# A change to a kernel

A Trainium2 kernel in Tile. Each change is traced through the code before it is run; then its result is given, and at the end why.

## The inputs

From the reference program:

~~~python
D_MODEL = 1024
BATCH = 1
SEQ = 1024
DEPTH = 1
PLE_DIM = 256
POOL_GROUPS = 4
POOL_WIDTH = D_MODEL // 2
POOL_GROUP_DIM = POOL_WIDTH // POOL_GROUPS
POOL_WINDOWS = (2, 4, 8, 16)
MAX_WINDOW = 16
LRU_WIDTH = D_MODEL
LRU_HEADS = 8
LRU_HEAD_DIM = LRU_WIDTH // LRU_HEADS
CONV_WIDTH = 4
LRU_C = 8.0
N_BRANCHES = 2
D_FF = ((8 * D_MODEL // 3 + 255) // 256) * 256
RMS_EPS = 1e-6
IN_COLS = POOL_WIDTH + 2 * LRU_WIDTH + N_BRANCHES * D_MODEL
kernel_name = "hybrid_pool_rglru_gated_block"
_drawn_inputs = setup_inputs
def setup_inputs(seed: int = 0) -> dict:
    key = jax.random.key(seed)
    ks = jax.random.split(key, 32)
    f32 = jnp.float32
    nrm = lambda k, shape, fan_in: jax.random.normal(k, shape, f32) * (fan_in ** -0.5)
    gain = lambda k, shape: 1.0 + 0.02 * jax.random.normal(k, shape, f32)
    small = lambda k, shape: 0.02 * jax.random.normal(k, shape, f32)
    u = jax.random.uniform(ks[14], (DEPTH, LRU_WIDTH), f32, 0.9, 0.999)
    s = u ** (1.0 / LRU_C)
    lru_lambda = jnp.log(s) - jnp.log1p(-s)
    return {
        "x": jax.random.normal(ks[0], (BATCH, SEQ, D_MODEL), f32),
        "p": jax.random.normal(ks[1], (DEPTH, BATCH, SEQ, PLE_DIM), f32),
        "norm1_g": gain(ks[2], (DEPTH, D_MODEL)),
        "w_in": nrm(ks[3], (DEPTH, D_MODEL, IN_COLS), D_MODEL),
        "b_gate": small(ks[4], (DEPTH, N_BRANCHES, D_MODEL)),
        "pool_w": nrm(ks[5], (DEPTH, POOL_GROUPS, POOL_GROUP_DIM, POOL_GROUP_DIM), POOL_GROUP_DIM),
        "pool_scale": 1.0 + 0.1 * jax.random.normal(ks[6], (DEPTH, POOL_WIDTH), f32),
        "pool_proj": nrm(ks[7], (DEPTH, POOL_WIDTH, D_MODEL), POOL_WIDTH),
        "conv_w": nrm(ks[8], (DEPTH, CONV_WIDTH, LRU_WIDTH), CONV_WIDTH),
        "conv_b": small(ks[9], (DEPTH, LRU_WIDTH)),
        "w_rg": nrm(ks[10], (DEPTH, LRU_HEADS, LRU_HEAD_DIM, LRU_HEAD_DIM), LRU_HEAD_DIM),
        "b_rg": small(ks[11], (DEPTH, LRU_HEADS, LRU_HEAD_DIM)),
        "w_ig": nrm(ks[12], (DEPTH, LRU_HEADS, LRU_HEAD_DIM, LRU_HEAD_DIM), LRU_HEAD_DIM),
        "b_ig": small(ks[13], (DEPTH, LRU_HEADS, LRU_HEAD_DIM)),
        "lru_lambda": lru_lambda,
        "lru_proj": nrm(ks[15], (DEPTH, LRU_WIDTH, D_MODEL), LRU_WIDTH),
        "w_out": nrm(ks[16], (DEPTH, D_MODEL, D_MODEL), D_MODEL),
        "norm2_g": gain(ks[17], (DEPTH, D_MODEL)),
        "w_ffn_in": nrm(ks[18], (DEPTH, D_MODEL, 2 * D_FF), D_MODEL),
        "w_ffn_out": nrm(ks[19], (DEPTH, D_FF, D_MODEL), D_FF),
        "ple_norm_g": gain(ks[20], (DEPTH, D_MODEL)),
        "w_ple_gate": nrm(ks[21], (DEPTH, D_MODEL, D_MODEL), D_MODEL),
        "w_ple_proj": nrm(ks[22], (DEPTH, PLE_DIM, D_MODEL), PLE_DIM),
        "final_g": gain(ks[23], (D_MODEL,)),
    }
def setup_inputs(seed=0):
    import zlib
    import numpy as np
    out = dict(_drawn_inputs(seed))
    spreads = {}
    factors = {'norm1_g': 5.045,
     'b_gate': 8.0,
     'b_rg': 8.0,
     'b_ig': 8.0,
     'norm2_g': 4.582,
     'ple_norm_g': 8.0,
     'final_g': 2.904}
    for name, (base, spread) in spreads.items():
        noise = np.random.default_rng([zlib.crc32(name.encode()), seed]).standard_normal(out[name].shape)
        drawn = base * np.exp(spread * noise) if base else spread * noise
        out[name] = __import__('jax').numpy.asarray(drawn.astype(out[name].dtype))
    for name, factor in factors.items():
        out[name] = (out[name] * factor).astype(out[name].dtype)
    return out
~~~

## The kernel

This version passes the check below.

~~~python
from contextlib import ExitStack
import concourse.bass as bass
import concourse.tile as tile
from concourse import mybir
from concourse._compat import with_exitstack
F32 = mybir.dt.float32
F32R = mybir.dt.float32r
AF = mybir.ActivationFunctionType
ALU = mybir.AluOpType
ET = mybir.EngineType
P = 128
D = 1024
T = 1024
H = 512
KD = D // P
DFF = 2816
NJ = DFF // P
PLE = 256
KP = PLE // P
NG = 4
NH = 8
EPS = 1e-6
LRU_C = 8.0
WSLOT = KD * P
NHOLD = 4
HOOK = 0
FILL = 1
SPLIT = 512
FF_BLOCKS = ((0, 6), (6, 12), (12, 17), (17, 22))
C_G1, C_BG, C_PS, C_CW, C_CB, C_BR, C_BI, C_LAM, C_G2, C_G3, C_GF = (
    0, 8, 24, 28, 60, 68, 76, 84, 92, 100, 108)
NCONST = 116
@with_exitstack
def hybrid_block(ctx: ExitStack, tc: tile.TileContext, xT, pT, vec, w_in, w_rgig, w_pool,
                 w_pproj, w_lru, w_out, w_fin, w_fout, w_pg, w_pp, outT):
    nc = tc.nc
    act, dve, pool, pe = nc.scalar, nc.vector, nc.gpsimd, nc.tensor
    cp = ctx.enter_context(tc.tile_pool(name="cp", bufs=1))
    wp = ctx.enter_context(tc.tile_pool(name="wp", bufs=1))
    ap_ = ctx.enter_context(tc.tile_pool(name="ap", bufs=1))
    pp = ctx.enter_context(tc.tile_pool(name="pp", bufs=4, space=bass.MemoryType.PSUM))
    ctx.enter_context(tc.manual_schedule(engines={ET.PE, ET.SP, ET.DVE, ET.Activation, ET.Pool}))
    NA = 43
    def at(name, dt=F32):
        return ap_.tile([P, T], dt, name=name, tag="a", bufs=NA)
    def ps():
        return pp.tile([P, T], F32, name="ps", tag="ps")
    cv = cp.tile([P, NCONST], F32, name="cv")
    mean = cp.tile([P, 1], F32, name="mean")
    pool.memset(mean, 1.0 / D)
    ones = cp.tile([P, P], F32, name="ones")
    pool.memset(ones, 1.0)
    ident = cp.tile([P, P], F32, name="ident")
    pool.memset(ident, 1.0)
    pool.affine_select(ident, ident, pattern=[[-1, P]], compare_op=ALU.is_equal, fill=0.0, base=0,
                       channel_multiplier=1)
    icnt = cp.tile([P, 16], F32, name="icnt")
    for t in range(16):
        pool.memset(icnt[:, t:t + 1], 1.0 / (t + 1))
    def col(base, i):
        return cv[:, base + i:base + i + 1]
    def split_l(dst, x, h):
        dve.tensor_tensor(dst, x, h.bitcast(F32), ALU.subtract)
    def split(x, name):
        h = at(name + "h", F32R)
        lo = at(name + "l", F32R)
        act.copy(h, x)
        split_l(lo, x, h)
        return h, lo
    def split_scaled(x, scale, name):
        h = at(name + "h", F32R)
        lo = at(name + "l", F32R)
        act.activation(h, x, AF.Copy, scale=scale)
        dve.scalar_tensor_tensor(lo, x, scale, h.bitcast(F32), ALU.mult, ALU.subtract)
        return h, lo
    held = {("pg", m): None for m in range(KD - NHOLD, KD)}
    held.update({("pp", m): "pp" for m in range(KD - NHOLD, KD)})
    packs = {}
    order = []
    ready = {}
    state = {"next": 0}
    def load_next():
        key, src, kk = order[state["next"]]
        state["next"] += 1
        n = kk * P
        raw = wp.tile([P, WSLOT], F32, name="wr", tag="wr", bufs=2)
        if key in held:
            if held[key] is None or held[key] not in packs:
                packs[held[key]] = at("hwh", F32R), at("hwl", F32R)
            wh, wl = packs[held[key]]
            if held[key] is not None:
                o = key[1] % NHOLD * n
                wh, wl = wh[:, o:o + n], wl[:, o:o + n]
        else:
            wh = wp.tile([P, WSLOT], F32R, name="wh", tag="wh", bufs=3)
            wl = wp.tile([P, WSLOT], F32R, name="wl", tag="wl", bufs=3)
        nc.sync.dma_start(raw[:, :n], src)
        act.copy(wh[:, :n], raw[:, :n])
        split_l(wl[:, :n], raw[:, :n], wh[:, :n])
        ready[key] = (wh, wl)
    def weights(key):
        while key not in ready:
            load_next()
        ahead = 2
        idx = next(i for i, o in enumerate(order) if o[0] == key)
        while state["next"] < len(order) and state["next"] <= idx + ahead:
            load_next()
        return ready.pop(key)
    def mm(out, w, xs, k0=0, t0=0, t1=T, hook=None):
        wh, wl = w
        n = len(xs)
        for k, (xh, xl) in enumerate(xs):
            if hook is not None and k == hook[0]:
                hook[1]()
            c = (k0 + k) * P
            a, b = wh[:, c:c + P], wl[:, c:c + P]
            for wt, xt, first, last in ((a, xh, k == 0, False), (a, xl, False, False),
                                        (b, xh, False, k == n - 1)):
                for s in range(t0, t1, H):
                    e = min(s + H, t1)
                    pe.matmul(out[:, s - t0:e - t0], wt, xt[:, s:e], start=first, stop=last)
    def add_square(x, ss, first, name):
        if first:
            act.activation(ss, x, AF.Square)
        else:
            sq = at("sq" + name)
            act.activation(sq, x, AF.Square)
            dve.tensor_add(ss, ss, sq)
    class Rstd:
        def __init__(self, ss, t0=0, t1=T):
            self.ss, self.t0, self.t1, self.n = ss, t0, t1, (t1 - t0) // P
        def sums(self):
            n = self.n
            self.ps = m = ps()
            for i in range(n):
                t = self.t0 + i * P
                pe.matmul(m[:, i:i + 1], self.ss[:, t:t + P], mean, start=True, stop=True)
            sm = cp.tile([P, 3, 8], F32, name="sm", tag="sm", bufs=2)
            v, r, t = (sm[:, i, :n] for i in range(3))
            dve.tensor_scalar(v, m[:, :n], EPS, None, ALU.add)
            act.activation(t, v, AF.Sqrt)
            dve.reciprocal(r, t)
            dve.tensor_mul(t, r, r)
            dve.tensor_mul(t, t, v)
            dve.tensor_scalar(t, t, -0.5, 1.5, ALU.mult, ALU.add)
            dve.tensor_mul(r, r, t)
            self.diag = at("diag")
            dve.tensor_tensor(
                self.diag[:, :n * P].rearrange("p (n x) -> p n x", n=n),
                ident.rearrange("p (o x) -> p o x", o=1).broadcast_to([P, n, P]),
                r.rearrange("p (n o) -> p n o", o=1).broadcast_to([P, n, P]), ALU.mult)
        def spread(self, keep=True):
            n = self.n * P
            for c in range(0, n, H):
                e = min(c + H, n)
                pe.matmul(self.ps[:, c:e], ones, self.diag[:, c:e], start=True, stop=True)
            if not keep:
                return self.ps[:, :n]
            rep = at("rstd")
            act.copy(rep[:, self.t0:self.t1], self.ps[:, :n])
            return rep
    ZP, ZL, ZG, ZS = 0, 4, 12, 20
    for c in range(NH):
        order.append((("in", ZG + c), w_in[ZG + c], KD))
        if c + 2 < NH:
            order.append((("in", ZL + c + 2), w_in[ZL + c + 2], KD))
        order.append((("rgig", c), w_rgig[c], 2))
    order += [(("in", ZS + 8), w_in[ZS + 8], KD), (("in", ZS + 9), w_in[ZS + 9], KD)]
    for m in range(KD):
        order.append((("lru", m), w_lru[m], KD))
        if m + 2 < KD:
            order.append((("in", ZS + 8 + m + 2), w_in[ZS + 8 + m + 2], KD))
    order += [(("in", ZP + g), w_in[ZP + g], KD) for g in reversed(range(NG))]
    order += [(("in", ZS), w_in[ZS], KD), (("pool", 0), w_pool, NG), (("in", ZS + 1), w_in[ZS + 1], KD)]
    for m in range(KD):
        order.append((("pproj", m), w_pproj[m], NG))
        if m + 2 < KD:
            order.append((("in", ZS + m + 2), w_in[ZS + m + 2], KD))
    order += [(("out", m), w_out[m], KD) for m in range(KD)]
    ff_seq = []
    for b, (j0, j1) in enumerate(FF_BLOCKS):
        for j in range(j0, j1):
            if not (b > 0 and j == j0):
                ff_seq.append(("g", j))
            ff_seq.append(("u", j))
        if b + 1 < len(FF_BLOCKS):
            ff_seq.append(("g", j1))
        ff_seq += [("o", b, m) for m in range(KD)]
    for it in ff_seq:
        if it[0] == "g":
            order.append((it, w_fin[it[1]], KD))
        elif it[0] == "u":
            order.append((it, w_fin[NJ + it[1]], KD))
        else:
            j0, j1 = FF_BLOCKS[it[1]]
            order.append((it, w_fout[it[2], :, j0 * P:j1 * P], j1 - j0))
    for m in range(KD):
        order += [(("pg", m), w_pg[m], KD), (("pp", m), w_pp[m], KP)]
    ss = at("ss1")
    xs, xks, w01 = [], [], []
    for c in (0, 1):
        w01.append([wp.tile([P, WSLOT], dt, name=nm, tag=nm, bufs=nb)
                    for nm, dt, nb in (("wr", F32, 2), ("wh", F32R, 3), ("wl", F32R, 3))])
    for k in range(KD):
        xks.append(at("x"))
    halves = [(c, a) for a in (0, WSLOT // 2) for c in (0, 1)]
    def load_half(c, a, queue):
        s = slice(a, a + WSLOT // 2)
        queue.dma_start(w01[c][0][:, s], w_in[ZL + c][:, s])
    def split_half(c, a):
        raw, wh, wl = (t[:, a:a + WSLOT // 2] for t in w01[c])
        act.copy(wh, raw)
        split_l(wl, raw, wh)
    nc.sync.dma_start(xks[0][:, :H], xT[0][:, :H])
    load_half(0, 0, act)
    nc.sync.dma_start(cv, vec)
    nc.sync.dma_start(xks[0][:, H:], xT[0][:, H:])
    load_half(1, 0, act)
    nc.sync.dma_start(xks[1], xT[1])
    for c in (0, 1):
        load_half(c, WSLOT // 2, nc.sync)
    for k in range(2, KD):
        nc.sync.dma_start(xks[k], xT[k])
    split_half(0, 0)
    for k in range(KD):
        xs.append(split_scaled(xks[k], col(C_G1, k), "xg"))
        if k == 0:
            split_half(1, 0)
        elif k == 1:
            split_half(0, WSLOT // 2)
            split_half(1, WSLOT // 2)
        if k > 1:
            add_square(xks[k - 2], ss, k == 2, "1")
    for k in (KD - 2, KD - 1):
        add_square(xks[k], ss, False, "1")
    lam = cv[:, C_LAM:C_LAM + NH]
    sc = cp.tile([P, 8, NH], F32, name="sc")
    e_, d_, s_, s2, acc, mx, nsp, psp = (sc[:, i, :] for i in range(8))
    act.activation(e_, lam, AF.Abs)
    act.activation(e_, e_, AF.Exp, scale=-1.0)
    dve.tensor_scalar(d_, e_, 2.0, None, ALU.add)
    dve.reciprocal(d_, d_)
    dve.tensor_mul(s_, e_, d_)
    dve.tensor_mul(s2, s_, s_)
    dve.tensor_scalar(acc, s2, 1.0 / 17, 1.0 / 15, ALU.mult, ALU.add)
    for q in (13, 11, 9, 7, 5, 3, 1):
        dve.tensor_mul(acc, acc, s2)
        dve.tensor_scalar(acc, acc, 1.0 / q, None, ALU.add)
    dve.tensor_mul(acc, acc, s_)
    dve.tensor_scalar(mx, lam, -1.0, 0.0, ALU.mult, ALU.max)
    dve.scalar_tensor_tensor(acc, acc, 2.0, mx, ALU.mult, ALU.add)
    dve.tensor_scalar(nsp, acc, -LRU_C, None, ALU.mult)
    dve.tensor_scalar(psp, acc, LRU_C, None, ALU.mult)
    def z_of(key):
        z = ps()
        mm(z, weights(key), xs)
        return z
    zl_ps = {}
    for c in (0, 1):
        zl_ps[c] = ps()
    for k in range(KD):
        xh, xl = xs[k]
        for c in (0, 1):
            _, wh, wl = w01[c]
            a, b = wh[:, k * P:(k + 1) * P], wl[:, k * P:(k + 1) * P]
            for wt, xt, first, last in ((a, xh, k == 0, False), (a, xl, False, False),
                                        (b, xh, False, k == KD - 1)):
                for s in (0, H):
                    pe.matmul(zl_ps[c][:, s:s + H], wt, xt[:, s:s + H], start=first, stop=last)
    def conv_first(c):
        z = at("zl")
        dve.tensor_mul(z, zl_ps.pop(c), rstd1)
        xc = at("xc")
        act.activation(xc, z, AF.Identity, scale=col(C_CW, 3 * NH + c), bias=col(C_CB, c))
        return z, xc
    def conv_taps(c, z, xc):
        for j in (2, 1, 0):
            d = 3 - j
            dve.scalar_tensor_tensor(xc[:, d:], z[:, :T - d], col(C_CW, j * NH + c), xc[:, d:],
                                     ALU.mult, ALU.add)
    def gates(c, pr, pi):
        r, ig, th, q = at("r"), at("ig"), at("th"), at("q")
        act.activation(r, pr, AF.Sigmoid, bias=col(C_BR, c))
        act.activation(ig, pi, AF.Sigmoid, bias=col(C_BI, c))
        act.activation(th, r, AF.Tanh, scale=psp[:, c:c + 1])
        act.activation(r, r, AF.Exp, scale=nsp[:, c:c + 1])
        act.activation(q, r, AF.Square)
        return r, ig, th, q
    ys = []
    gls = {}
    xcs = {}
    chain = None
    def slot_a(c, product):
        nonlocal chain
        product()
        nxt = c + 1 if c + 1 < NH else None
        if nxt is not None:
            z, xcn = conv_first(nxt)
        if chain is not None:
            r, ig, th, q = gates(c - 1, *chain)
            xc = xcs.pop(c - 1)[0]
        if nxt is not None:
            conv_taps(nxt, z, xcn)
        if chain is not None:
            dve.tensor_mul(ig, ig, xc)
            dve.scalar_tensor_tensor(th, q, 1.0, th, ALU.add, ALU.mult)
            dve.tensor_scalar(th, th, 0.0, None, ALU.max)
            chain = (r, ig, th)
        if nxt is not None:
            xcs[nxt] = (xcn, split(xcn, "xc"))
    def slot_b(c, product, evacuate):
        nonlocal chain
        product()
        if chain is not None:
            r, ig, th = chain
            act.activation(th, th, AF.Sqrt)
            pool.memset(th[:, 0:1], 1.0)
            dve.tensor_mul(ig, ig, th)
            dve.tensor_tensor_scan(ig, r, ig, 0.0, ALU.mult, ALU.add)
        evacuate()
        if chain is not None:
            gl = gls.pop(c - 1)
            dve.tensor_mul(gl, gl, ig)
            ys.append(split(gl, "y"))
            chain = None
    def gelu(c, z):
        gl = at("gl")
        dve.tensor_mul(gl, z, rstd1)
        act.activation(gl, gl, AF.Gelu_apprx_tanh)
        gls[c] = gl
    norm1 = Rstd(ss)
    rstd1 = None
    for c in range(NH):
        hold = {}
        def product_a(c=c, hold=hold):
            hold["z"] = z_of(("in", ZG + c))
        def product_b(c=c):
            if c + 2 < NH:
                zl_ps[c + 2] = z_of(("in", ZL + c + 2))
        if c == 0:
            z0 = ps()
            mm(z0, weights(("in", ZG)), xs, hook=(1, norm1.sums))
            rstd1 = norm1.spread()
            convs = [conv_first(i) for i in (0, 1)]
            gelu(0, z0)
            for i, (z, xc) in enumerate(convs):
                conv_taps(i, z, xc)
                xcs[i] = (xc, split(xc, "xc"))
                if i == 0:
                    product_b()
        else:
            slot_a(c, product_a)
            slot_b(c, product_b, lambda: gelu(c, hold["z"]))
        w = weights(("rgig", c))
        pr, pi = ps(), ps()
        mm(pr, w, [xcs[c][1]], 0)
        mm(pi, w, [xcs[c][1]], 1)
        chain = (pr, pi)
    def gate(i, z=None):
        z = z_of(("in", ZS + i)) if z is None else z
        g = at("g")
        dve.tensor_mul(g, z, rstd1)
        act.activation(g, g, AF.Sigmoid, bias=col(C_BG, i))
        return g
    zs = []
    slot_a(NH, lambda: zs.append(z_of(("in", ZS + 8))))
    g1 = {}
    def gate_0():
        g1[0] = gate(8, zs[0])
    slot_b(NH, lambda: zs.append(z_of(("in", ZS + 9))), gate_0)
    g1[1] = gate(9, zs[1])
    t1 = []
    for m in range(KD):
        y = ps()
        mm(y, weights(("lru", m)), ys)
        g = g1.pop(m)
        dve.tensor_mul(g, g, y)
        t1.append(g)
        if m + 2 < KD:
            g1[m + 2] = gate(8 + m + 2)
    mixed = []
    pooled = {}
    for gi in reversed(range(NG)):
        w = 2 << gi
        zp_ps = z_of(("in", ZP + gi))
        z = at("zp")
        dve.tensor_mul(z, zp_ps, rstd1)
        cur = z
        for i in range(gi + 1):
            d = 1 << i
            nxt = at("ws")
            pool.tensor_copy(nxt[:, :d], cur[:, :d])
            dve.tensor_add(nxt[:, d:], cur[:, d:], cur[:, :T - d])
            cur = nxt
        dve.tensor_mul(cur[:, :w], cur[:, :w], icnt[:, :w])
        dve.tensor_sub(cur[:, :w], cur[:, :w], z[:, :w])
        dve.scalar_tensor_tensor(cur[:, w:], cur[:, w:], 1.0 / w, z[:, w:], ALU.mult, ALU.subtract)
        pooled[gi] = split(cur, "pl")
    g0 = {0: gate(0)}
    wpl = weights(("pool", 0))
    for gi in range(NG):
        mx_ps = ps()
        mm(mx_ps, wpl, [pooled[gi]], gi)
        mixed.append(split_scaled(mx_ps, col(C_PS, gi), "mx"))
    g0[1] = gate(1)
    ms = []
    for m in range(KD):
        y = ps()
        mm(y, weights(("pproj", m)), mixed)
        g = g0.pop(m)
        dve.tensor_mul(g, g, y)
        dve.tensor_add(g, g, t1[m])
        ms.append(split(g, "m"))
        if m + 2 < KD:
            g0[m + 2] = gate(m + 2)
    hs, vs = [], []
    ss2 = at("ss2")
    for m in range(KD):
        o = ps()
        w = weights(("out", m))
        xk = at("xr")
        nc.sync.dma_start(xk, xT[m])
        mm(o, w, ms)
        dve.tensor_add(xk, xk, o)
        hs.append(xk)
        vs.append(split_scaled(xk, col(C_G2, m), "v"))
        add_square(xk, ss2, m == 0, "2")
    rstd2 = None
    fs, sg = {}, {}
    ss3 = None
    v2 = []
    pls = []
    for it in ff_seq:
        if it == ("o", len(FF_BLOCKS) - 2, 0):
            for k in range(KP):
                pk = at("pk")
                nc.sync.dma_start(pk, pT[k])
                pls.append(split(pk, "p"))
        o = ps()
        if it[0] in "gu":
            if rstd2 is None:
                norm2 = Rstd(ss2)
                mm(o, weights(it), vs, hook=(4, norm2.sums))
                rstd2 = norm2.spread()
            else:
                mm(o, weights(it), vs)
            j = it[1]
            a = at("ff")
            dve.tensor_mul(a, o, rstd2)
            if it[0] == "g":
                act.activation(a, a, AF.Silu)
                sg[j] = a
            else:
                dve.tensor_mul(a, a, sg.pop(j))
                fs[j] = split(a, "f")
        else:
            _, b, m = it
            j0, j1 = FF_BLOCKS[b]
            mm(o, weights(it), [fs[j] for j in range(j0, j1)])
            dve.tensor_add(hs[m], hs[m], o)
            if b == len(FF_BLOCKS) - 1:
                v2.append(split_scaled(hs[m], col(C_G3, m), "v2"))
                if m == 0:
                    ss3 = at("ss3")
                add_square(hs[m], ss3, m == 0, "3")
    ss4 = at("ss4")
    norm3 = Rstd(ss3)
    rstd3 = None
    kept = {}
    def weight_of(key):
        if key in held:
            if key not in kept:
                kept[key] = weights(key)
            return kept[key]
        return weights(key)
    def ple(m, t0, t1, hook=None, fill=lambda: None):
        nonlocal rstd3
        n = t1 - t0
        z = ps()
        mm(z, weight_of(("pg", m)), v2, 0, t0, t1, hook)
        e = ps()
        mm(e, weight_of(("pp", m)), pls, 0, t0, t1)
        if rstd3 is None:
            rstd3 = norm3.spread()
        g = at("pg")[:, :n]
        hm = hs[m][:, t0:t1]
        dve.tensor_mul(g, z[:, :n], rstd3[:, t0:t1])
        act.activation(g, g, AF.Sigmoid)
        fill()
        dve.tensor_mul(g, g, e[:, :n])
        dve.tensor_add(hm, hm, g)
        if m == 0:
            act.activation(ss4[:, t0:t1], hm, AF.Square)
        else:
            sq = at("sq4")[:, :n]
            act.activation(sq, hm, AF.Square)
            fill()
            dve.tensor_add(ss4[:, t0:t1], ss4[:, t0:t1], sq)
    def finish(rstd4, m, t0, t1):
        hm = hs[m][:, t0:t1]
        dve.scalar_tensor_tensor(hm, hm, col(C_GF, m), rstd4, ALU.mult, ALU.mult)
        nc.sync.dma_start(outT[m, :, t0:t1], hm)
    for m in range(KD - NHOLD):
        ple(m, 0, T, (4, norm3.sums) if m == 0 else None)
    for m in range(KD - NHOLD, KD):
        ple(m, 0, SPLIT)
    first, second = Rstd(ss4, 0, SPLIT), Rstd(ss4, SPLIT, T)
    rstd4 = None
    left = list(range(KD))
    def some():
        for _ in range(min(FILL, len(left)) if rstd4 is not None else 0):
            finish(rstd4, left.pop(0), 0, SPLIT)
    for m in range(KD - NHOLD, KD):
        i = m - (KD - NHOLD)
        ple(m, SPLIT, T, (5, first.sums) if i == HOOK else None, some)
        if i == HOOK:
            rstd4 = first.spread(False)
        if m < KD - 1:
            some()
    second.sums()
    while left:
        some()
    rstd4 = second.spread(False)
    for m in range(KD):
        finish(rstd4, m, SPLIT, T)
def kernel(**inputs):
    import numpy as np
    import concourse.bacc as bacc
    from concourse.bass_utils import run_bass_kernel_spmd
    a = {k: np.asarray(v) for k, v in inputs.items()}
    def cols(v):
        return v.reshape(-1, P).T
    def tiles(w):
        k, m = w.shape
        return np.ascontiguousarray(
            w.reshape(k // P, P, m // P, P).transpose(2, 1, 0, 3)).reshape(m // P, P, k)
    vec = np.concatenate([
        cols(a["norm1_g"][0]), cols(a["b_gate"][0].reshape(-1)), cols(a["pool_scale"][0]),
        cols(a["conv_w"][0].reshape(-1)), cols(a["conv_b"][0]), cols(a["b_rg"][0].reshape(-1)),
        cols(a["b_ig"][0].reshape(-1)), cols(a["lru_lambda"][0]), cols(a["norm2_g"][0]),
        cols(a["ple_norm_g"][0]), cols(a["final_g"])], axis=1)
    arrays = {
        "xT": a["x"][0].T.reshape(KD, P, T),
        "pT": a["p"][0, 0].T.reshape(KP, P, T),
        "vec": vec,
        "w_in": tiles(a["w_in"][0]),
        "w_rgig": np.concatenate([a["w_rg"][0], a["w_ig"][0]], axis=2),
        "w_pool": a["pool_w"][0].transpose(1, 0, 2).reshape(P, NG * P),
        "w_pproj": tiles(a["pool_proj"][0]),
        "w_lru": tiles(a["lru_proj"][0]),
        "w_out": tiles(a["w_out"][0]),
        "w_fin": tiles(a["w_ffn_in"][0]),
        "w_fout": tiles(a["w_ffn_out"][0]),
        "w_pg": tiles(a["w_ple_gate"][0]),
        "w_pp": tiles(a["w_ple_proj"][0]),
    }
    arrays = {k: np.ascontiguousarray(v) for k, v in arrays.items()}
    nc = bacc.Bacc("TRN2", target_bir_lowering=False, num_devices=1)
    args = [nc.dram_tensor(k, v.shape, F32, kind="ExternalInput").ap() for k, v in arrays.items()]
    args.append(nc.dram_tensor("outT", (KD, P, T), F32, kind="ExternalOutput").ap())
    with tile.TileContext(nc) as tc:
        hybrid_block(tc, *args)
    r = run_bass_kernel_spmd(nc, [arrays], core_ids=[0])
    got = np.asarray(r.results[0]["outT"])
    return np.ascontiguousarray(got.reshape(D, T).T).reshape(1, T, D)
~~~

## The check

Each version is built for the chip and then run in the instruction-level simulator with its race detector on. The run must end, and the outputs must be finite and agree with the reference within bounds. A version can fail by a data race, a semaphore race, a deadlock, NaN or inf, wrong values, a read of memory that it has not written, or a refusal by the build. The simulator fills memory that was never written with NaN and refuses most reads of bytes that still belong to an earlier tile. Tile gives a tile its slot at its first write; tiles of one tag take their slots in the order in which the code first writes them, while other ready work may be reordered; a deadlock over slots is found when the kernel is built. The race detector takes semaphore waits and drains, with what follows from them, as order. Queue order serves between TensorE's matmuls and transposes, except in the row-tile case below; on another engine it does not order a compute instruction's write after an earlier compute instruction's read, whatever the distance. It also counts as data races, when nothing orders them, two engines on one PSUM bank and 32-partition quadrant, reads included; two matmuls from different row tiles of one tiling mode into one bank and quadrant; and two Pool instructions in which different Q7 cores both read or both write the same 16 partitions, the cores being counted from each operand's start partition. A wait on an engine's compute instruction covers its earlier compute instructions. Most reads of SBUF or PSUM bytes last written under another tensor's name are refused, padding included.

## Change 1, to the kernel above

~~~diff
--- before.py
+++ after.py
@@ -48,8 +48,6 @@
     cv = cp.tile([P, NCONST], F32, name="cv")
     mean = cp.tile([P, 1], F32, name="mean")
     pool.memset(mean, 1.0 / D)
-    ones = cp.tile([P, P], F32, name="ones")
-    pool.memset(ones, 1.0)
     ident = cp.tile([P, P], F32, name="ident")
     pool.memset(ident, 1.0)
     pool.affine_select(ident, ident, pattern=[[-1, P]], compare_op=ALU.is_equal, fill=0.0, base=0,
@@ -98,10 +96,9 @@
         act.copy(wh[:, :n], raw[:, :n])
         split_l(wl[:, :n], raw[:, :n], wh[:, :n])
         ready[key] = (wh, wl)
-    def weights(key):
+    def weights(key, ahead=2):
         while key not in ready:
             load_next()
-        ahead = 2
         idx = next(i for i, o in enumerate(order) if o[0] == key)
         while state["next"] < len(order) and state["next"] <= idx + ahead:
             load_next()
@@ -110,8 +107,8 @@
         wh, wl = w
         n = len(xs)
         for k, (xh, xl) in enumerate(xs):
-            if hook is not None and k == hook[0]:
-                hook[1]()
+            if hook is not None and k in hook:
+                hook[k]()
             c = (k0 + k) * P
             a, b = wh[:, c:c + P], wl[:, c:c + P]
             for wt, xt, first, last in ((a, xh, k == 0, False), (a, xl, False, False),
@@ -144,16 +141,12 @@
             dve.tensor_mul(t, t, v)
             dve.tensor_scalar(t, t, -0.5, 1.5, ALU.mult, ALU.add)
             dve.tensor_mul(r, r, t)
-            self.diag = at("diag")
-            dve.tensor_tensor(
-                self.diag[:, :n * P].rearrange("p (n x) -> p n x", n=n),
-                ident.rearrange("p (o x) -> p o x", o=1).broadcast_to([P, n, P]),
-                r.rearrange("p (n o) -> p n o", o=1).broadcast_to([P, n, P]), ALU.mult)
+            self.r = r
         def spread(self, keep=True):
             n = self.n * P
-            for c in range(0, n, H):
-                e = min(c + H, n)
-                pe.matmul(self.ps[:, c:e], ones, self.diag[:, c:e], start=True, stop=True)
+            for i in range(self.n):
+                pe.matmul(self.ps[:, i * P:(i + 1) * P], self.r[:, i:i + 1].broadcast_to([P, P]),
+                          ident, start=True, stop=True)
             if not keep:
                 return self.ps[:, :n]
             rep = at("rstd")
@@ -162,14 +155,14 @@
     ZP, ZL, ZG, ZS = 0, 4, 12, 20
     for c in range(NH):
         order.append((("in", ZG + c), w_in[ZG + c], KD))
-        if c + 2 < NH:
-            order.append((("in", ZL + c + 2), w_in[ZL + c + 2], KD))
+        i = ZL + c + 2 if c + 2 < NH else ZS + c + 2
+        order.append((("in", i), w_in[i], KD))
         order.append((("rgig", c), w_rgig[c], 2))
-    order += [(("in", ZS + 8), w_in[ZS + 8], KD), (("in", ZS + 9), w_in[ZS + 9], KD)]
+    order += [(("in", ZS + 8 + m), w_in[ZS + 8 + m], KD) for m in (2, 3)]
     for m in range(KD):
         order.append((("lru", m), w_lru[m], KD))
-        if m + 2 < KD:
-            order.append((("in", ZS + 8 + m + 2), w_in[ZS + 8 + m + 2], KD))
+        if m + 4 < KD:
+            order.append((("in", ZS + 8 + m + 4), w_in[ZS + 8 + m + 4], KD))
     order += [(("in", ZP + g), w_in[ZP + g], KD) for g in reversed(range(NG))]
     order += [(("in", ZS), w_in[ZS], KD), (("pool", 0), w_pool, NG), (("in", ZS + 1), w_in[ZS + 1], KD)]
     for m in range(KD):
@@ -233,24 +226,6 @@
             add_square(xks[k - 2], ss, k == 2, "1")
     for k in (KD - 2, KD - 1):
         add_square(xks[k], ss, False, "1")
-    lam = cv[:, C_LAM:C_LAM + NH]
-    sc = cp.tile([P, 8, NH], F32, name="sc")
-    e_, d_, s_, s2, acc, mx, nsp, psp = (sc[:, i, :] for i in range(8))
-    act.activation(e_, lam, AF.Abs)
-    act.activation(e_, e_, AF.Exp, scale=-1.0)
-    dve.tensor_scalar(d_, e_, 2.0, None, ALU.add)
-    dve.reciprocal(d_, d_)
-    dve.tensor_mul(s_, e_, d_)
-    dve.tensor_mul(s2, s_, s_)
-    dve.tensor_scalar(acc, s2, 1.0 / 17, 1.0 / 15, ALU.mult, ALU.add)
-    for q in (13, 11, 9, 7, 5, 3, 1):
-        dve.tensor_mul(acc, acc, s2)
-        dve.tensor_scalar(acc, acc, 1.0 / q, None, ALU.add)
-    dve.tensor_mul(acc, acc, s_)
-    dve.tensor_scalar(mx, lam, -1.0, 0.0, ALU.mult, ALU.max)
-    dve.scalar_tensor_tensor(acc, acc, 2.0, mx, ALU.mult, ALU.add)
-    dve.tensor_scalar(nsp, acc, -LRU_C, None, ALU.mult)
-    dve.tensor_scalar(psp, acc, LRU_C, None, ALU.mult)
     def z_of(key):
         z = ps()
         mm(z, weights(key), xs)
@@ -267,6 +242,25 @@
                                         (b, xh, False, k == KD - 1)):
                 for s in (0, H):
                     pe.matmul(zl_ps[c][:, s:s + H], wt, xt[:, s:s + H], start=first, stop=last)
+    sc = cp.tile([P, 8, NH], F32, name="sc")
+    e_, d_, s_, s2, acc, mx, nsp, psp = (sc[:, i, :] for i in range(8))
+    def softplus():
+        lam = cv[:, C_LAM:C_LAM + NH]
+        act.activation(e_, lam, AF.Abs)
+        act.activation(e_, e_, AF.Exp, scale=-1.0)
+        dve.tensor_scalar(d_, e_, 2.0, None, ALU.add)
+        dve.reciprocal(d_, d_)
+        dve.tensor_mul(s_, e_, d_)
+        dve.tensor_mul(s2, s_, s_)
+        dve.tensor_scalar(acc, s2, 1.0 / 17, 1.0 / 15, ALU.mult, ALU.add)
+        for q in (13, 11, 9, 7, 5, 3, 1):
+            dve.tensor_mul(acc, acc, s2)
+            dve.tensor_scalar(acc, acc, 1.0 / q, None, ALU.add)
+        dve.tensor_mul(acc, acc, s_)
+        dve.tensor_scalar(mx, lam, -1.0, 0.0, ALU.mult, ALU.max)
+        dve.scalar_tensor_tensor(acc, acc, 2.0, mx, ALU.mult, ALU.add)
+        dve.tensor_scalar(nsp, acc, -LRU_C, None, ALU.mult)
+        dve.tensor_scalar(psp, acc, LRU_C, None, ALU.mult)
     def conv_first(c):
         z = at("zl")
         dve.tensor_mul(z, zl_ps.pop(c), rstd1)
@@ -288,11 +282,23 @@
         return r, ig, th, q
     ys = []
     gls = {}
+    zs = {}
+    g1 = {}
+    def gate(i, z=None):
+        z = z_of(("in", ZS + i)) if z is None else z
+        g = at("g")
+        dve.tensor_mul(g, z, rstd1)
+        act.activation(g, g, AF.Sigmoid, bias=col(C_BG, i))
+        return g
+    def gates_of_y():
+        for i in list(zs):
+            g1[i] = gate(8 + i, zs.pop(i))
     xcs = {}
     chain = None
     def slot_a(c, product):
         nonlocal chain
         product()
+        gates_of_y()
         nxt = c + 1 if c + 1 < NH else None
         if nxt is not None:
             z, xcn = conv_first(nxt)
@@ -330,6 +336,9 @@
         gls[c] = gl
     norm1 = Rstd(ss)
     rstd1 = None
+    def spread1():
+        nonlocal rstd1
+        rstd1 = norm1.spread()
     for c in range(NH):
         hold = {}
         def product_a(c=c, hold=hold):
@@ -337,10 +346,11 @@
         def product_b(c=c):
             if c + 2 < NH:
                 zl_ps[c + 2] = z_of(("in", ZL + c + 2))
+            else:
+                zs[c + 2 - NH] = z_of(("in", ZS + c + 2))
         if c == 0:
             z0 = ps()
-            mm(z0, weights(("in", ZG)), xs, hook=(1, norm1.sums))
-            rstd1 = norm1.spread()
+            mm(z0, weights(("in", ZG), 1), xs, hook={1: norm1.sums, 6: spread1})
             convs = [conv_first(i) for i in (0, 1)]
             gelu(0, z0)
             for i, (z, xc) in enumerate(convs):
@@ -348,6 +358,7 @@
                 xcs[i] = (xc, split(xc, "xc"))
                 if i == 0:
                     product_b()
+            softplus()
         else:
             slot_a(c, product_a)
             slot_b(c, product_b, lambda: gelu(c, hold["z"]))
@@ -356,19 +367,12 @@
         mm(pr, w, [xcs[c][1]], 0)
         mm(pi, w, [xcs[c][1]], 1)
         chain = (pr, pi)
-    def gate(i, z=None):
-        z = z_of(("in", ZS + i)) if z is None else z
-        g = at("g")
-        dve.tensor_mul(g, z, rstd1)
-        act.activation(g, g, AF.Sigmoid, bias=col(C_BG, i))
-        return g
-    zs = []
-    slot_a(NH, lambda: zs.append(z_of(("in", ZS + 8))))
-    g1 = {}
-    def gate_0():
-        g1[0] = gate(8, zs[0])
-    slot_b(NH, lambda: zs.append(z_of(("in", ZS + 9))), gate_0)
-    g1[1] = gate(9, zs[1])
+    def next_gate(i):
+        def product():
+            zs[i] = z_of(("in", ZS + 8 + i))
+        return product
+    slot_a(NH, next_gate(2))
+    slot_b(NH, next_gate(3), gates_of_y)
     t1 = []
     for m in range(KD):
         y = ps()
@@ -376,8 +380,8 @@
         g = g1.pop(m)
         dve.tensor_mul(g, g, y)
         t1.append(g)
-        if m + 2 < KD:
-            g1[m + 2] = gate(8 + m + 2)
+        if m + 4 < KD:
+            g1[m + 4] = gate(8 + m + 4)
     mixed = []
     pooled = {}
     for gi in reversed(range(NG)):
@@ -440,7 +444,7 @@
         if it[0] in "gu":
             if rstd2 is None:
                 norm2 = Rstd(ss2)
-                mm(o, weights(it), vs, hook=(4, norm2.sums))
+                mm(o, weights(it), vs, hook={4: norm2.sums})
                 rstd2 = norm2.spread()
             else:
                 mm(o, weights(it), vs)
@@ -501,7 +505,7 @@
         dve.scalar_tensor_tensor(hm, hm, col(C_GF, m), rstd4, ALU.mult, ALU.mult)
         nc.sync.dma_start(outT[m, :, t0:t1], hm)
     for m in range(KD - NHOLD):
-        ple(m, 0, T, (4, norm3.sums) if m == 0 else None)
+        ple(m, 0, T, {4: norm3.sums} if m == 0 else None)
     for m in range(KD - NHOLD, KD):
         ple(m, 0, SPLIT)
     first, second = Rstd(ss4, 0, SPLIT), Rstd(ss4, SPLIT, T)
@@ -512,7 +516,7 @@
             finish(rstd4, left.pop(0), 0, SPLIT)
     for m in range(KD - NHOLD, KD):
         i = m - (KD - NHOLD)
-        ple(m, SPLIT, T, (5, first.sums) if i == HOOK else None, some)
+        ple(m, SPLIT, T, {5: first.sums} if i == HOOK else None, some)
         if i == HOOK:
             rstd4 = first.spread(False)
         if m < KD - 1:
~~~

### Trace

1. The hunks in order.
- `ones` (cp, 512 B per partition) and its memset go.
- `weights` gains `ahead=2`.
- `mm` takes a dict hook.
- `Rstd.sums` drops the `diag` tile (tag "a") and keeps `self.r`. `spread` becomes n matmuls of [P,P] from `self.r` and `ident`.
- `order`: heads 6 and 7 now load ZS+8 and ZS+9, then ZS+10 and ZS+11, and the lru loop interleaves `m + 4`.
- The softplus block moves into `softplus()`, called at c == 0.
- `zs` becomes a dict; `g1` and `gate` move up; `gates_of_y` runs inside `slot_a`.
- `spread1` runs at k=6 of head 0's product, with `ahead` 1.
- `product_b` fills `zs` for c = 6, 7, and `next_gate` replaces the tail.
- Remaining `hook=` callers become dicts.

2. Does the new spread compute the same matrix? Formerly `out[j, x] = sum_p ones[p, j] * ident[p, x] * r[p, i]`, which is r[x, i]. Now the stationary operand is `self.r[:, i:i + 1].broadcast_to([P, P])`, so out[j, x] = sum_p r[p, i] * ident[p, x] = r[x, i]. For i = 0 this fills columns 0:128, for i = 3 columns 384:512, for i = 7 columns 896:1024. None crosses a 512-column bank line. Token i*128+x matches what `sums` put in column i from `self.ss[:, t:t + P]`. The values agree.

3. Are the operands legal? Both are fp32 in SBUF, 128 partitions, with dim 0 stepping one row; the stationary free dim has step 0 and count 128, which fits the step/count form in the Trainium skill's SBUF page. Output is fp32 in one bank. The sliced source has a size-1 dimension, which is what broadcasting needs.

4. Could the several start=True matmuls in one bank spoil each other? The Trainium skill's PSUM page says `first_mm` clears written bits over the bank, not data. Each matmul here is a single-member group on its own columns, with no later accumulation, so earlier columns keep their data. The open group of z0 lies in another `ps` slot of two whole banks, untouched by those clears. In `m`, DVE reads columns 0:8 before spread overwrites them. That read feeds v, hence r, hence the spread matmul, so the chain orders it.

5. Who owns `self.r`, and until when? `sm` has bufs=2. `dve.tensor_mul(r, r, t)` is its final write. PE reads it in `spread`. norm1's tile ends at spread1, norm2's and norm3's at their spreads, and `first` is spread before `second.sums()`. At most one is live at once. `ident` is filled by Pool memset and affine_select under its own name. No other line names `ones`.

6. Hook inside head 0. `mm(z0, ..., hook={1: norm1.sums, 6: spread1})`: k=0 writes z0; k=1 makes sums; k=2..5 matmuls run; k=6 spreads. `nonlocal rstd1` binds the outer variable, assigned None just before, and `conv_first` reads it only afterwards. PSUM slots: zl_ps[0], zl_ps[1], z0, norm ps = 4 of 4. `product_b` then needs a fifth, but norm ps was released by `act.copy(rep...)`, written earlier.

7. Can PE at k=6 wait on itself? It needs r from DVE, and Act's Sqrt. Before these, Act and DVE hold the splits for ZG+0 and ZL+2. Tag wh (3 bufs): w01 takes two, ZG+0 the third, ZL+2 reuses w01[0], whose last readers are the zl_ps matmuls, queued on PE before z0. Nothing waits on z0's own later matmuls. The next `weights(("in", ZL+2))` has idx 1 and loads to index 3: rgig0 into w01[1]'s slot and ZG+1 into ZG+0's slot, both with readers already queued. No cycle.

8. Does `order` match consumption? c=0: ZG0, ZL2, rgig0. c=5: ZG5, ZL7, rgig5. c=6: ZG6, ZS+8, rgig6, and `product_b` uses `ZS + c + 2` = ZS+8. c=7: ZS+9. Tail: ZS+10 and ZS+11 by `next_gate(2)` and `next_gate(3)`. lru 0 then ZS+12, up to lru 3 then ZS+15; lru 4..7 follow alone. Every key is consumed once, in order.

9. Do gates get the right index? Head 6 sets zs[0], popped in `slot_a(7)` as `gate(8)`. Head 7 sets zs[1]; `slot_a(8)` adds zs[2] and pops both as gates 9 and 10; `slot_b(8)` makes gate 11. The lru loop pops g1[0..3], then g1[4..7] created at m=0..3. `list(zs)` copies the keys, so popping inside the loop is safe.

10. PSUM slots around the tail. After head 6: zs[0], pr6, pi6 live; z6 was evacuated by gelu. `slot_a(7)` product takes the fourth, then gates_of_y and gates free three. `slot_b(7)`: z7 and zs[1]; gelu frees z7; pr7, pi7 make three. `slot_a(8)`: zs[2] is the fourth, again followed by evacuations. `slot_b(8)` needs one. Never a fifth live tile before a release.

11. Tag "a" with 43 slots.
- `slot_a(7)`: xs 16, rstd1 1, ys 12, gl6 1, xc6 and xc7 with splits 6, g1[0] 1, then r/ig/th/q 4 = 41, even counting xc6's spent splits.
- `slot_a(8)`: 16+1+14+1+3+3 gates+4 = 42, again counting spent splits; 40 without them.
- `slot_b(8)`, after q and xc7 end: 16+1+14+1+r/ig/th 3+3 = 38, then th and r end, g1[3] comes and y7's pair: under 43.
- lru loop: 16+1+16 plus four gates = 37; each m < 4 adds one, reaching 41, then level. No slot deadlock.

12. Is softplus in time? nsp and psp are first read in `gates(0)` in `slot_a(1)`. `softplus()` runs at the end of the c == 0 branch, before head 1. `cv` has long been loaded. It assigns no outer name except its local `lam` and `q`, and it writes through the views. The arithmetic is unchanged.

13. Remaining hooks: norm2 at 4, norm3 at 4, first at 5; lists have 8 entries, so each fires once, and `ple` passes the dict on to `mm`. A plain None is still guarded by `hook is not None`.

14. Weighing: no step ended in a fault. The riskiest new access is PE's broadcast read of `self.r` in the middle of z0's accumulation. It is closed by the dependency on `dve.tensor_mul(r, r, t)`, by separate banks, and by earlier-queued releases of the weight slots. The tightest count is 42 of 43 in `slot_a(8)`. The forecast is a pass, the remaining doubt being the builder's treatment of a step-0 stationary operand.

Verdict before the run: it passes the check (chance of passing: 88 in 100).

### Result

The version passed the check.

## Why change 1 passed

A near version read memory that it had not written, or went out of bounds:

~~~text
RuntimeError: Attempt to read data for sbuf tensor sc_281 (id: 48) accessed memory that's uninitialized
~~~

From that version to this one:

~~~diff
--- before.py
+++ after.py
@@ -251,4 +251,5 @@
         dve.tensor_scalar(d_, e_, 2.0, None, ALU.add)
         dve.reciprocal(d_, d_)
+        dve.tensor_mul(s_, e_, d_)
         dve.tensor_mul(s2, s_, s_)
         dve.tensor_scalar(acc, s2, 1.0 / 17, 1.0 / 15, ALU.mult, ALU.add)
~~~

The softplus chain was deleted from one place and retyped inside `softplus()`, where its temporaries are views of the one tile `sc`. It could most easily break by losing a line. `dve.tensor_mul(s_, e_, d_)` is the only first writer of `s_`; the next line, `dve.tensor_mul(s2, s_, s_)`, reads it, and `dve.tensor_mul(acc, acc, s_)` reads it again.

The near version differs only in that line. Its message names tensor `sc_281` and uninitialized memory; the likely reader is the `s2` multiply, since it is the first to read `s_`. The rule comes from the check: a version can fail by a read of memory that it has not written, as by this VectorE read of `s_`. Allocating `sc` writes none of the bytes that its views name.

In this version every view is written before its read: `e_` from `lam`, then `d_`, `s_`, `s2`, `acc`, `mx`, and last `nsp` and `psp`. The call at the end of the `c == 0` branch precedes `slot_a(1)`, whose `gates` first reads `psp` and `nsp`.

The new PE read of `self.r` follows `dve.tensor_mul(r, r, t)`. The spread values still equal r[x, i], and each 128-column output stays within a bank.

The trace in hindsight. The forecast of a pass rests on steps 2 to 11, whose recounts hold: four PSUM slots before the releases, 41 tag "a" tiles in `slot_a(7)`, 42 in `slot_a(8)`, and 41 at the end of the lru loop's growth. Step 12 is the one nearest the near version's fault. Its "The arithmetic is unchanged" is true, but it does not list the writer of `s_` or of the other views. The result settles step 14's doubt about whether the build and simulator accept a step-0 stationary operand; its behaviour on a chip is not run.

To carry over. When a chain of in-place arithmetic moves into a function and its temporaries are views of one tile, match the moved lines one for one and name the first writer of each view before its first read.
